# A change to a kernel

A Trainium2 kernel in raw Bass. Each change is traced through the code before it is run; then its result is given, and at the end why.

## The inputs

From the reference program:

~~~python
D_MODEL = 2048
BATCH = 1
SEQ = 256
DEPTH = 1
CHUNK = 64
N_MIXERS = 2
N_RWKV = (DEPTH + N_MIXERS - 1) // N_MIXERS
N_MAMBA = DEPTH // N_MIXERS
RWKV_HEAD = 64
RWKV_HEADS = D_MODEL // RWKV_HEAD
LORA_DECAY = 96
LORA_ICLR = 96
LORA_VALUE = 64
LORA_GATE = 256
GN_EPS = 64e-5
SSM_INNER = 2 * D_MODEL
SSM_HEAD = 64
SSM_HEADS = SSM_INNER // SSM_HEAD
SSM_GROUPS = 8
SSM_HPG = SSM_HEADS // SSM_GROUPS
SSM_STATE = 128
SSM_CONV = 4
SSM_BC = SSM_GROUPS * SSM_STATE
SSM_CONV_DIM = SSM_INNER + 2 * SSM_BC
SSM_PROJ = SSM_INNER + SSM_CONV_DIM + SSM_HEADS
FFN_HIDDEN = 5504
FFN_CONV = 3
RMS_EPS = 1e-6
N_MOD = 6
ATTN_WIDTH = D_MODEL // 2
HEAD_DIM = 64
N_Q_HEADS = ATTN_WIDTH // HEAD_DIM
N_KV_HEADS = 2
GROUP = N_Q_HEADS // N_KV_HEADS
KV_WIDTH = N_KV_HEADS * HEAD_DIM
WINDOW = 128
BLOCK = 128
RNN_WIDTH = D_MODEL - ATTN_WIDTH
RNN_HEAD_DIM = 128
N_RNN_HEADS = RNN_WIDTH // RNN_HEAD_DIM
MIX_WIDTH = ATTN_WIDTH + RNN_WIDTH
D_FF = 4 * D_MODEL
EPS = 1e-6
def setup_inputs(seed=0):
    out = dict(first_inputs(seed))
    for name, value in second_inputs(seed + 1).items():
        if name != "x":
            out[name + "_2"] = value
    return out
def setup_inputs(seed=0):
    import zlib
    import numpy as np
    out = dict(_drawn_inputs(seed))
    spreads = {}
    factors = {'rwkv_w1': 3.418,
     'rwkv_w2': 3.391,
     'rwkv_a0': 2.79,
     'rwkv_ln_b': 8.0,
     'ffn_conv_b': 8.0,
     'rnn_lb_logits_2': 8.0,
     'rnn_norm_gain_2': 2.827,
     'attn_sinks_2': 2.728,
     'attn_out_gain_2': 3.177}
    for name, (base, spread) in spreads.items():
        noise = np.random.default_rng([zlib.crc32(name.encode()), seed]).standard_normal(out[name].shape)
        drawn = base * np.exp(spread * noise) if base else spread * noise
        out[name] = jnp.asarray(drawn.astype(out[name].dtype))
    for name, factor in factors.items():
        out[name] = (out[name] * factor).astype(out[name].dtype)
    return out
~~~

## The kernel

This version passes the check below. Parts that the changes do not touch are left out, as marked.

~~~python
from contextlib import ExitStack
import numpy as np
import concourse.bass as bass
from concourse import mybir
ALU = mybir.AluOpType
ACT = mybir.ActivationFunctionType
AX = mybir.AxisListType.X
F32 = mybir.dt.float32
FR = mybir.dt.float32r
U32 = mybir.dt.uint32
P = 128
T = 256
# ... lines 13 to 40 left out
    at, out = 0, {}
# ... lines 42 to 48 left out
    def up(self, name, by=1):
        self[name] = self.get(name, 0) + by
        return self[name]
class Steps:
    def __init__(self, sem, names):
        self.sem, self.n = sem, len(names)
        self.place = {name: i + 1 for i, name in enumerate(names)}
    def __call__(self, b, name):
        return self.sem, b * self.n + self.place[name]
# ... lines 58 to 63 left out
class Gemm:
    def __init__(self, groups, tile0):
        self.groups, self.tile0 = groups, tile0
        self.first, self.end = groups[0][0]["number"], groups[-1][-1]["number"] + 1
# ... lines 68 to 72 left out
def two_blocks(nc, A):
    ctx = ExitStack()
    with ctx:
        def sem(name):
            return ctx.enter_context(nc.semaphore("s_" + name))
        def sb(stack, name, shape, dt=F32):
            return stack.enter_context(nc.sbuf_tensor(name, shape, dt))
# ... lines 80 to 90 left out
        def plan_gemm(W, segments, k_tiles):
            groups = []
            for segs in segments:
                width = sum(n for _, n in segs) * P
                chunks = []
                for k in range(0, len(k_tiles), 4):
                    ks = k_tiles[k:k + 4]
                    parts, at = [], 0
                    for first, n in segs:
                        src = W[ks[0] * P:(ks[-1] + 1) * P, first * P:(first + n) * P].rearrange(
# ... lines 101 to 116 left out
        g_o = plan_gemm(wo_, quads, list(range(ND)))
# ... lines 118 to 154 left out
        end_s = len(stream)
        for n, c in enumerate(flat(g_o)):
# ... lines 157 to 171 left out
        for gm in [g_r, g_k, g_v, g_o] + [x for p in g_f for x in p] + [g_p, g_o2] + [x for p in g_m for x in p]:
            if gm in (g_r, g_o, g_f[0][0], g_p, g_o2):
# ... lines 174 to 178 left out
                tile_bank.append(b)
                tile_before.append(in_bank.get(b))
                in_bank[b] = i
        s_first, s_x0, s_l1 = sem("first"), sem("x0"), sem("l1")
        s_raw = [sem(f"raw{i}") for i in range(RAWN)]
        s_wh, s_wl, s_used, s_tile = sem("wh"), sem("wl"), sem("used"), sem("tile")
        s_evh, s_acc, s_ev = sem("evh"), sem("acc"), sem("ev")
        s_adp, s_row, s_rowc = sem("adp"), sem("row"), sem("rowc")
        s_ada, s_adamm, s_mod = sem("ada"), sem("adamm"), sem("mod")
        s_bar = sem("bar")
        s_sc, s_bt, s_ga, s_gb = sem("sc"), sem("bt"), sem("ga"), sem("gb")
        s_sq, s_sp, s_sqmm, s_rt, s_rst = sem("sq"), sem("sp"), sem("sqmm"), sem("rt"), sem("rst")
        s_nm, s_h, s_pad, s_sh, s_mix, s_lora, s_lo = (
            sem("nm"), sem("h"), sem("pad"), sem("sh"), sem("mix"), sem("lora"), sem("lo"))
        s_xh, s_xl = sem("xh"), sem("xl")
        s_rs, s_xn, s_pm, s_pg, s_um = sem("rs"), sem("xn"), sem("pm"), sem("pg"), sem("um")
        s_utz, s_ut, s_cv, s_cv1, s_cv2, s_sl, s_gv = (
            sem("utz"), sem("ut"), sem("cv"), sem("cv1"), sem("cv2"), sem("sl"), sem("gv"))
        s_fh, s_fl = sem("fh"), sem("fl")
        s_y0, s_y1, s_y2 = sem("y0"), sem("y1"), sem("y2")
        s_m64, s_lw0, s_lw1, s_z0 = sem("m64"), sem("lw0"), sem("lw1"), sem("z0")
        s_di, s_kdd, s_kz, s_kd, s_vtp, s_vt, s_mk = (
            sem("di"), sem("kdd"), sem("kz"), sem("kd"), sem("vtp"), sem("vt"), sem("mk"))
# ... lines 202 to 208 stand in the diff
        zA = Steps(sem("zA"), "sq lg rs ln".split())
        zV = Steps(sem("zV"), "mean nrm add out".split())
        tP = Steps(sem("tP"), [f"{x}{lv}" for lv in range(6) for x in "wtq" if x != "t" or 0 < lv < 5])
        tV = Steps(sem("tV"), [f"{x}{lv}" for lv in range(6) for x in "wtq" if x != "t" or lv < 5])
        sP = Steps(sem("sP"), "u0 t0 s0 y0 u1 t1 s1 y1 u2 t2 s2 y2 u3 t3 y3".split())
        sA = Steps(sem("sA"), "r0 r1 r2 r3 y1".split())
        sV = Steps(sem("sV"), "u0 stt0 sd0 st0 u1 stt1 sd1 st1 u2 stt2 sd2 u3".split())
        halves_of = [f"L{n}_{i}" for n in range(8) for i in range(2)]
        gP = Steps(sem("gP"), "d0 d1 L0_0 L0_1 it0 it1".split() + halves_of[2:]
                   + "o0 o1 n0 o2 n1 o3 n2 n3 b0 b1 b2 b3".split())
        gA = Steps(sem("gA"), "lb f q g cq1 ck1 it0 it1".split()
                   + [f"{x}{n}" for n in range(2, 7) for x in ("cq", "ck")] + "L5_0 L5_1 cq7 ck7".split()
                   + "L6_0 L6_1 L7_0 L7_1 sq0 sq1 sq2 sq3 rt".split())
        gV = Steps(sem("gV"), "lb0 lb2 lb3 lbr lb4 lb5 ff ky fq e1 d0 d1 q1 k1".split()
                   + [x for n in range(MASKED) for x in (f"L{n}_0", f"L{n}_1", f"e{n + 2}", f"q{n + 2}", f"k{n + 2}")]
                   + "q7 k7 og0 og1 og2 og3 rs rc fin0 fin1 fin2 fin3".split())
        hP = Steps(sem("hP"), "sc tr av".split())
        hA = Steps(sem("hA"), "ex pr pt".split())
        hV = Steps(sem("hV"), "ss mx nm dn rc".split())
        def ada_half_no(number, k):
            return number + 1 if number < EARLY else EARLY + 2 * (number - EARLY) + k + 1
        def ada_done(number):
            return ada_half_no(number, 1)
        chunk_done, n_used = {}, 0
        for gm in [g_r, g_k, g_v, g_o] + [x for p in g_f for x in p] + [g_p, g_o2] + [x for p in g_m for x in p]:
# ... lines 234 to 241 left out
        V = sb(ctx, "V", [P, NVEC])
# ... lines 243 to 256 left out
        pair_yu = ctx.enter_context(nc.psum_tensor("ps45", [P, 2, 512], F32))
        banks += [pair_yu[:, 0, :], pair_yu[:, 1, :]]
        banks += [ctx.enter_context(nc.psum_tensor(f"ps{i}", [P, 512], F32)) for i in range(6, 8)]
        RAW, ACC, WH, WL = {}, {}, {}, {}
        def raw_ring(stack, tag):
            RAW[tag] = sb(stack, f"RAW{tag}", [P, DEPTH[tag], 2048])
            if tag in "asb":
                ACC[tag] = sb(stack, f"ACC{tag}", [P, 1 if tag == "b" else 2, 1024])
        def weight_rings(stack, tag):
            WH[tag] = sb(stack, f"WH{tag}", [P, WN, 2048], FR)
            WL[tag] = sb(stack, f"WL{tag}", [P, WN, 2048], FR)
        st_a = ExitStack()
        HV = sb(st_a, "HV", [P, ND, T + 1])
        TH = sb(st_a, "TH", [96, T])
        AL = sb(st_a, "AL", [96, T])
        SG = sb(st_a, "SG", [P, 2, T])
        K = sb(st_a, "K", [P, ND, T])
        W2 = sb(st_a, "W2", [96, 256])
        A2 = sb(st_a, "A2", [96, 256])
        st_raw = ExitStack()
        raw_ring(st_raw, "a")
        st_r = ExitStack()
        XA = sb(st_r, "XA", [P, ND, 2 * T], FR)
        weight_rings(st_r, "a")
# ... lines 281 to 287 stand in the diff
        TS = sb(st_s, "TS", [P, 8, 64])
        WS = sb(st_s, "WS", [P, 8, 64])
        QSS = [sb(st_s, f"QS{q}", [P, 8, 64]) for q in range(2)]
        ST = sb(st_s, "ST", [P, 2, 64])
        STT = XX[:, 3, 0:P].rearrange("p (i n) -> p i n", i=2)
        SD = sb(st_s, "SD", [P, 2, 128])
# ... lines 294 to 299 stand in the diff
        RS = RST[:, :].rearrange("p (m n) -> p m n", m=4)
        Y1s = [MX[:, 2 * q:2 * q + 2, :].rearrange("p i t -> p (i t)") for q in range(2)]
        Y2 = XX[:, 0:2, :].rearrange("p i t -> p (i t)")
        st_f = ExitStack()
        FA = sb(st_f, "FA", [P, 15, 2 * T], FR)
        UT = sb(st_f, "UT", [P, 4, T + 2])
        CVR = sb(st_f, "CVR", [P, 4, T])
        st_f.close()
        st_c = ExitStack()
        PJ = sb(st_c, "PJ", [P, NP_, T])
        st_b = ExitStack()
        raw_ring(st_b, "b")
        XB = sb(st_b, "XB", [P, ND, 2 * T], FR)
        weight_rings(st_b, "b")
        st_b.close()
        st_e = ExitStack()
        KY = sb(st_e, "KY", [P, 8, T])
        FQ = sb(st_e, "FQ", [P, 8, T])
        AM = sb(st_e, "AM", [P, 16, P])
        IT = sb(st_e, "IT", [P, 16, P])
        AU = sb(st_e, "AU", [P, 8, P])
        HN = sb(st_e, "HN", [P, 16])
        st_e.close()
# ... lines 323 to 452 left out
        ROUND = [("a", "z"), ("a", "a"), ("e", "m1"), ("a", "n"), ("e", "v"), ("p", "w"), ("a", "bt0"),
                 ("a", "bt1"), ("a", "g0"), ("a", "g1"), ("a", "g2"), ("a", "g3"), ("e", "g"), ("a", "bb"),
                 ("a", "bv")]
        READER = {"z": (aA, "s1"), "a": (aA, "a1"), "n": (aV, "max"), "bt0": (aA, "bkt0"),
                  "bt1": (aA, "bkt1"), "g0": (aV, "gm0"), "g1": (aV, "gm1"), "g2": (aV, "gm2"), "g3": (aV, "gm3"),
                  "bb": (aV, "bo"), "bv": (aA, "uv1"), "m1": (zV, "mean"), "v": (zA, "lg"),
# ... lines 459 to 474 left out
        def a_bank(b, name):
            return side_bank["a", b, name]
# ... lines 477 to 519 left out
        def g8(x):
            return x.rearrange("p (m n) -> p m n", m=8)
        AT_STATS = {(1, 0): (0, 1, 2), (1, 1): (3, 4, 5), (2, 0): (6, 7)}
        first_banks = [tile_bank[g_o2.tile0 + t] for t in range(4)]
        o_banks = [banks[b][:, :] for b in range(7) if b not in first_banks]
        b_banks = o_banks + [banks[7][:, :]]
        f_uses = []
        for (a, a_end), (f1, f2) in zip(thirds, g_f):
            for g, chunks in enumerate(f1.groups):
                i0 = a + 2 * g
                f_uses.append((i0, min(2, a_end - i0)))
        ring_of = [("a", 0, end_r, None), ("s", end_r, end_s, (s_bar, 4)), ("b", end_s, end_p, (s_bar, 8)),
                   ("d", end_p, end_m, (s_tile, g_p.tile_end))]
        def tag_of(i):
            return next(tag for tag, lo, hi, _ in ring_of if lo <= i < hi)
        def acc_of(tag, piece):
            return ACC[tag][:, 0 if tag == "b" else piece % 2, :]
        slot_of, landed, seen = [], [], [0] * RAWN
        for tag, lo, hi, _ in ring_of:
            for i in range(lo, hi):
                slot = (i - lo) % DEPTH[tag]
                slot_of.append(slot)
                seen[slot] += 16 * len(stream[i]["parts"])
# ... lines 543 to 551 stand in the diff
                            sp.wait_ge(s_ada, ada_done(old["number"]))
                            if old["number"] < EARLY:
                                sp.wait_ge(s_adp, old["number"] + 1)
                        else:
                            sp.wait_ge(s_wl, old["number"] + 1)
                    for dst, src in stream[i]["parts"]:
                        sp.dma_start(dst(RAW[tag], slot_of[i]), src).then_inc(s_raw[slot_of[i]], 16)
            for q in range(4):
                sp.wait_ge(s_xn, 3 * ND + 4 * q + 4)
                sp.dma_start(A["out"][:, 4 * q:4 * q + 4, :], X[:, 4 * q:4 * q + 4, :]).then_inc(s_out, 16)
            sp.wait_ge(s_out, 64)
        def tensor_program(pe):
            tally = Tally()
            at = [0]
            last7 = [None]
            def take7():
                if last7[0] is not None:
                    pe.wait_ge(*last7[0])
            def early_half(i):
                item = stream[i]
                piece, kc = item["piece"], item["kc"]
                if kc == 0 and piece == 1:
                    take7()
# ... lines 575 to 582 left out
            def early_rows(piece):
                pe.wait_ge(s_ada, ada_done(8 * piece + 7))
# ... lines 585 to 589 left out
            def early_column(piece):
# ... lines 591 to 596 left out
                mm.then_inc(s_adamm, 1)
# ... lines 598 to 608 left out
            def walk_to(end):
                while at[0] < end:
# ... lines 611 to 614 left out
                    elif item["kind"] == "ada" and item["kc"] == 7:
                        piece = item["piece"]
                        pe.wait_ge(s_ada, ada_done(item["number"]))
# ... lines 618 to 621 left out
                        mm.then_inc(s_adamm, 1)
                        last7[0] = (s_mod, piece + 1)
            def walk(number):
                walk_to(place[number] + 1)
# ... lines 626 to 637 left out
            def rms(stage, n, first=0):
                for j in range(first, n):
# ... lines 640 to 693 left out
            def side(r):
                b = r + 1 if r < 7 else None
                e = r - 2 if r > 1 else None
                if b is not None:
# ... lines 698 to 704 left out
                    mm.then_inc(aP.sem, 1)
# ... lines 706 to 709 left out
                    mm.then_inc(aP.sem, 1)
# ... lines 711 to 714 left out
                if b is not None:
                    pe.wait_ge(*aA(b, "sq"))
                    pe.matmul(take("a", b, "n")[:, :], blk, kp[:, :], start=True, stop=True).then_inc(aP.sem, 1)
                yield
                if e is not None:
                    pe.wait_ge(*zA(e, "sq"))
                    pe.matmul(take("e", e, "v")[:, :], blk, Y2, start=True, stop=True).then_inc(zP.sem, 1)
                yield
                if r in (2, 4, 6, 8):
                    piece = 5 + r // 2
                    bank = take("p", r, "w")
                    pe.wait_ge(s_ada, ada_done(8 * piece + 7))
# ... lines 727 to 729 left out
                    mm.then_inc(s_adamm, 1)
                yield
                yield
                if b is not None:
                    pe.wait_ge(*aV(b, "bk"))
                    for gg in range(2):
# ... lines 736 to 738 left out
                        mm.then_inc(aP.sem, 1)
                    yield
                    pe.wait_ge(*aV(b, "ar0"))
                    for gg in range(2):
                        bank = [take("a", b, f"g{2 * gg + h}") for h in range(2)]
                        for m in range(4):
                            for h in range(2):
# ... lines 746 to 748 left out
                                if m == 3:
                                    mm.then_inc(aP.sem, 1)
                        yield
                if e is not None:
                    pe.wait_ge(s_lw1, 16 * e + 16)
                    bank = take("e", e, "g")
                    for i in range(2):
                        for k in range(2):
                            mm = pe.matmul(bank[:, i * T:(i + 1) * T], G2[:, k, i * P:(i + 1) * P], SG[:, k, :],
                                           start=(k == 0), stop=(k == 1))
                    mm.then_inc(zP.sem, 1)
                if b is not None:
                    pe.wait_ge(*aV(b, "bo1"))
                    pe.matmul(take("a", b, "bb")[:, :], blk, BO[:, :], start=True, stop=True).then_inc(aP.sem, 1)
                    bank = take("a", b, "bv")
# ... lines 764 to 766 left out
                    mm.then_inc(aP.sem, 1)
                yield
            def stage_t(b):
                GM, QS = sets[b % 3]["GM"], QSS[b % 2]
                pe.wait_ge(*aV(b, "gm3"))
                if b:
                    pe.wait_ge(*tV(b - 1, "q5"))
                for lv in range(6):
                    if lv:
                        pe.wait_ge(*tV(b, f"t{lv - 1}"))
# ... lines 777 to 782 left out
                    pe.wait_ge(*tV(b, f"w{lv}"))
                    if lv:
                        pe.wait_ge(*tV(b, f"q{lv - 1}"))
# ... lines 786 to 797 left out
            def stage_s(b):
# ... lines 799 to 801 left out
                pe.wait_ge(*aA(b, "uv1"))
                pe.wait_ge(*aG(b, "zu"))
                pe.wait_ge(*aV(b, "gm3"))
                for c in range(4):
# ... lines 806 to 819 left out
                    mm.then_inc(sP.sem, 1)
                    yield
                    pe.wait_ge(*sA(b, f"r{c}"))
                    if c == 0:
                        pe.wait_ge(*tV(b, "q5"))
# ... lines 825 to 829 left out
                    mm.then_inc(sP.sem, 1)
                    yield
                    pe.wait_ge(*sV(b, f"u{c}"))
                    if c < 3:
                        pe.wait_ge(*aA(b, "bkt1"))
# ... lines 835 to 839 left out
                        mm.then_inc(sP.sem, 1)
# ... lines 841 to 849 left out
                    mm.then_inc(sP.sem, 1)
                    yield
            def heads():
                for n in range(66):
# ... lines 854 to 871 left out
                    if n % 4 == 1 and h:
# ... lines 873 to 878 left out
                        bo = banks[7]
                        pe.matmul(bo[o, 0:P], VT[:, 0, d], PT[:, sl, 0:P], start=True, stop=True)
                        pe.matmul(bo[o, P:2 * P], VT[:, 0, d], PT[:, sl, P:2 * P], start=True, stop=False)
                        pe.matmul(bo[o, P:2 * P], VT[:, 1, d], PT[:, sl, 2 * P:3 * P], start=False,
# ... lines 883 to 913 left out
            def hgrn():
# ... lines 915 to 953 left out
                for step in range(5):
# ... lines 955 to 965 left out
                    if step:
                        pe.wait_ge(*gA(0, f"sq{step - 1}"))
# ... lines 968 to 1029 left out
            at[0] = end_s
            barrier(pe, tally)
            lim = g_p.end
            gemm(g_o, xb, lambda k: (s_xl, split_at["o"] + k + 1), lim, hook=stat_behind("o"))
# ... lines 1034 to 1048 left out
            for f1, f2 in g_m:
                first, final = f1 is g_m[0][0], f2 is g_m[-1][1]
                gemm(f1, xd, lambda k: (s_xl, split_at["m"] + k + 1), lim, stage="m" if first else None)
# ... lines 1052 to 1055 left out
        def scalar_program(act):
            tally = Tally()
            at = [0]
            def walk(number):
                while at[0] <= place[number]:
                    i = at[0]
                    item = stream[i]
                    at[0] += 1
                    if item["kind"] == "w":
                        n, size, tag = item["number"], item["size"], tag_of(i)
                        act.wait_ge(*landed[i])
                        if n >= WN:
                            act.wait_ge(*chunk_done[n - WN])
                        act.activation(WH[tag][:, n % WN, 0:size], RAW[tag][:, slot_of[i], 0:size],
                                       ACT.Copy).then_inc(s_wh, 1)
# ... lines 1071 to 1075 left out
            def root(stage):
                act.wait_ge(s_sqmm, sum_end[stage])
                act.activation(rst(stage), banks[7][:, 0:T], ACT.Sqrt, scale=1.0 / (P * n_sq[stage]),
# ... lines 1079 to 1084 left out
            def squared(stage, gm, j, n_pg):
# ... lines 1086 to 1088 left out
                act.activation(R[:, j, :], R[:, j, :], ACT.Copy, scale=GB[:, j:j + 1]).then_inc(s_rs, 1)
# ... lines 1090 to 1097 left out
            def residual(stage, gm, first):
                for j in range(first, ND):
                    square_of(stage, gm, j)
                root(stage)
                for j in range(12, ND):
                    act.activation(R[:, j, :], R[:, j, :], ACT.Copy, scale=GB[:, j:j + 1]).then_inc(s_rs, 1)
            def raw_norm(stage, behind, dst, gain, first):
                for j in range(ND):
                    if j in (5, 9):
                        walk(first + j // 4 + 1)
                    act.wait_ge(s_xn, xn_at[behind] + j // 2 * 2 + 2)
                    act.activation(dst(j)[:, 0:T], X[:, j, :], ACT.Copy, scale=vec(gain, j, 1)).then_inc(s_xh, 1)
                    square(stage, j, X[:, j, :])
            def gemm(gm, limit, evac, hook=None, evac_first=()):
                for g, chunks in enumerate(gm.groups):
                    for ci, ch in enumerate(chunks):
                        walk(min(ch["number"] + 2, limit - 1))
# ... lines 1115 to 1149 left out
            def prenorm(stage, dst, scale, bias, first):
                for j in range(ND):
                    if j in (8, 12):
                        walk(first + j // 4)
                    i = (mx_at[stage] + j) % 4
                    act.wait_ge(s_nm, nm_at[stage] + j + 1)
                    act.activation(MX[:, i, :], MX[:, i, :], ACT.Identity, scale=scale(j),
# ... lines 1157 to 1159 left out
            def side(r):
                b = r + 1 if r < 7 else None
                e = r - 2 if r > 1 else None
                if b is not None:
                    s, j0 = sets[b % 3], 2 * b
                    BKT, UV = s["BKT"], s["UV"]
                    if b:
                        act.wait_ge(*aV(b - 1, "bo1"))
                    for i in range(2):
                        a = act.activation(b2(kk)[:, i, :], K[:, j0 + i, :], ACT.Copy, scale=vec("rwkv_k_k", j0 + i, 1))
                    a.then_inc(aA.sem, 1)
                    act.wait_ge(*aA(b, "kk"))
                    act.activation(kp[:, :], kk[:, :], ACT.Square).then_inc(aA.sem, 1)
                    act.wait_ge(*aP(b, "z"))
                    for i in range(2):
                        a = act.activation(b2(sig)[:, i, :], a_bank(b, "z")[:, i * T:(i + 1) * T], ACT.Sigmoid,
                                           bias=vec("rwkv_w0", j0 + i, 1))
                    a.then_inc(aA.sem, 1)
                    act.wait_ge(*aP(b, "a"))
                    for i in range(2):
                        a = act.activation(b2(a_)[:, i, :], a_bank(b, "a")[:, i * T:(i + 1) * T], ACT.Sigmoid,
                                           bias=vec("rwkv_a0", j0 + i, 1))
                    a.then_inc(aA.sem, 1)
                yield
                if e is not None:
# ... lines 1185 to 1207 stand in the diff
                    act.activation(Y2, e_bank(e, "v")[:, :], ACT.Ln, scale=1.0 / 64, bias=cst("eps_head")).then_inc(
                        zA.sem, 1)
                    act.wait_ge(*zA(e, "lg"))
                    act.activation(Y2, Y2, ACT.Exp, scale=-0.5).then_inc(zA.sem, 1)
                yield
                yield
                if e is not None:
                    y, k0 = Y1s[e % 2], 2 * e
                    act.wait_ge(*zV(e, "nrm"))
                    for i in range(2):
                        yi = y[:, i * T:(i + 1) * T]
                        a = act.activation(yi, yi, ACT.Identity, scale=vec("rwkv_ln_w", k0 + i, 1),
                                           bias=vec("rwkv_ln_b", k0 + i, 1))
                    a.then_inc(zA.sem, 1)
                yield
                if b is not None:
                    if b > 2:
                        act.wait_ge(*sP(b - 3, "y3"))
                    for gg in range(2):
                        act.wait_ge(*aP(b, f"bt{gg}"))
                        act.activation(BKT[:, 4 * gg:4 * gg + 4, :], b4(a_bank(b, f"bt{gg}")),
                                       ACT.Copy).then_inc(aA.sem, 1)
                    yield
                    yield
                    yield
                    bvv = b4(a_bank(b, "bv"))
                    act.wait_ge(*aP(b, "bv"))
                    act.activation(UV[0:64, :, 0, :], bvv[0:64], ACT.Copy)
                    act.activation(UV[64:128, :, 1, :], bvv[64:128], ACT.Copy).then_inc(aA.sem, 1)
                yield
            def stage_s(b):
                for c in range(4):
# ... lines 1240 to 1242 left out
                    act.wait_ge(*sP(b, f"u{c}"))
# ... lines 1244 to 1247 left out
                act.wait_ge(*sP(b, "y3"))
# ... lines 1249 to 1252 left out
            def heads():
                for n in range(66):
                    h = n // 4
                    sl = h % 2
                    if n % 4 == 0 and h < 16:
                        sm = SM[:, h, :]
                        act.wait_ge(*hV(h, "nm"))
                        act.activation(SS[:, sl, 0:128], SS[:, sl, 0:128], ACT.Exp, bias=sm[:, 0:1],
                                       accum_out=sm[:, 2:3])
                        act.activation(SS[:, sl, 128:384], SS[:, sl, 128:384], ACT.Exp, bias=sm[:, 1:2],
                                       accum_out=sm[:, 3:4])
                        act.activation(sm[:, 4:6], sm[:, 0:2], ACT.Exp,
                                       bias=vec("attn_sinks_2", h, 1)).then_inc(hA.sem, 1)
                    if n % 4 == 1:
                        if h < 16:
                            sm = SM[:, h, :]
                            act.wait_ge(*hV(h, "rc"))
                            act.activation(SS[:, sl, 0:128], SS[:, sl, 0:128], ACT.Copy, scale=sm[:, 6:7])
                            act.activation(SS[:, sl, 128:384], SS[:, sl, 128:384], ACT.Copy,
                                           scale=sm[:, 7:8]).then_inc(hA.sem, 1)
# ... lines 1273 to 1281 left out
            def gained(j):
                act.wait_ge(s_nm, nm_at["at"] + j + 1)
                act.activation(R[:, j, :], MX[:, (mx_at["at"] + j) % 4, :], ACT.Copy,
                               scale=vec("attn_out_gain_2", j, 1)).then_inc(s_h, 1)
            def beside_p():
                slots = heads()
                def hook(g, ci, ch):
# ... lines 1289 to 1300 left out
                    if g == 6 and ci == 1:
                        act.wait_ge(*gV(0, "lb2"))
                        act.activation(LB[:, :, 1:3], LB[:, :, 1:3], ACT.Exp).then_inc(gA.sem, 1)
# ... lines 1304 to 1320 left out
            def hgrn():
# ... lines 1322 to 1358 left out
                walk(g_o2.first)
                copies(4)
                copies(5)
                walk(g_o2.first + 1)
# ... lines 1363 to 1387 left out
                act.wait_ge(*gV(0, "rs"))
                act.activation(HN[:, :], HN[:, :], ACT.Sqrt).then_inc(gA.sem, 1)
                walk(g_o2.first + 2)
# ... lines 1391 to 1398 left out
            def h_tile(j):
                act.wait_ge(s_gb, 1 + j // 8)
                act.wait_ge(s_nm, nm_at["x"] + j + 1)
                act.activation(HV[:, j, 1:T + 1], MX[:, mx_no("x", j) % 4, :], ACT.Identity, scale=GA[:, j:j + 1],
# ... lines 1403 to 1411 left out
            h_tile(0)
            h_tile(1)
            for j in range(6):
                if j == 4:
                    row_copy(2)
                h_tile(j + 2)
                xa_hi("r", j)
            walk(0)
            xa_hi("r", 6)
            walk(1)
            row_copy(3)
            xa_hi("r", 7)
            h_tile(8)
            h_tile(9)
            for j in range(8, ND):
                if j in (10, 13):
                    walk(2 + j // 13)
                if j < ND - 2:
                    h_tile(j + 2)
                xa_hi("r", j)
            gemm(g_r, g_v.end, evac_to(to_r), mix_hook("k"), evac_first=(3,))
            gemm(g_k, g_v.end, evac_to(to_k), mix_hook("v"), evac_first=(3,))
            gemm(g_v, g_v.end, evac_to(to_v))
# ... lines 1435 to 1445 stand in the diff
            act.wait_ge(s_gb, 3)
            prenorm("f", xb, lambda j: GA[:, j:j + 1], lambda j: MOD[:, 48 + j:48 + j + 1], g_f[0][0].first)
            n_ut, n_val, group, f2_end = 0, 0, 0, None
            act.wait_ge(s_utz, 1)
            for f1, f2 in g_f:
                for g, chunks in enumerate(f1.groups):
                    for ch in chunks:
                        walk(min(ch["number"] + 2, lim - 1))
                    i0, nt = f_uses[group]
                    group += 1
                    for t in range(2 * nt):
                        i, u = f1.base[g] + t, (n_ut + t) % 4
                        act.wait_ge(s_tile, i + 1)
                        if n_ut + t >= 4:
                            act.wait_ge(s_cv2, n_ut + t - 3)
                        act.activation(UT[:, u, 2:T + 2], banks[tile_bank[i]][:, 0:T], ACT.Copy).then_inc(s_evh, 1)
                    if n_val:
                        act.wait_ge(s_fl, n_val)
                    for t in range(2 * nt):
                        i, u = f1.base[g] + t, (n_ut + t) % 4
                        tile = i0 + t if t < nt else NF + i0 + t - nt
                        act.wait_ge(s_ev, i + 1)
                        act.activation(CVR[:, u, :], UT[:, u, 2:T + 2], ACT.Identity,
                                       scale=V[:, cwo + 172 + tile:cwo + 172 + tile + 1],
# ... lines 1470 to 1487 left out
            raw_norm("p", "f2", xb, "mix_pre_gain_2", g_p.first)
# ... lines 1489 to 1497 left out
            raw_norm("m", "o2", xd, "mlp_pre_gain_2", g_m[0][0].first)
            n_um, f2_end = 0, None
            for f1, f2 in g_m:
                for g, chunks in enumerate(f1.groups):
                    for ch in chunks:
                        walk(min(ch["number"] + 2, lim - 1))
# ... lines 1504 to 1521 left out
        def vector_program(dve):
# ... lines 1523 to 1525 left out
            def ada_finish(now=None):
                while unread and (now is None or unread[0][1] + 3 <= now):
                    piece = unread.pop(0)[0]
                    dve.wait_ge(s_adamm, piece + 1)
# ... lines 1530 to 1532 left out
            def ada_half(i, k):
# ... lines 1534 to 1538 left out
                if j:
                    dve.wait_ge(s_ada, ada_half_no(stream[i]["number"], k) - 1)
                    dve.scalar_tensor_tensor(out=acc, in0=src, scalar=SC[:, j:j + 1], in1=acc, op0=ALU.mult,
                                             op1=ALU.add).then_inc(s_ada, 1)
                else:
                    if piece > 1:
                        dve.wait_ge(s_adamm, piece if tag == "b" else piece - 1)
                    dve.tensor_scalar(acc, src, SC[:, j:j + 1], None, ALU.mult).then_inc(s_ada, 1)
# ... lines 1547 to 1564 left out
            def walk(number):
                walk_to(place[number] + 1)
# ... lines 1567 to 1577 left out
            def gemm(gm, limit, evac, hook=None, evac_first=()):
                for g, chunks in enumerate(gm.groups):
                    for ci, ch in enumerate(chunks):
# ... lines 1581 to 1585 left out
                        walk(min(ch["number"] + 2, limit - 1))
# ... lines 1587 to 1599 left out
            def accumulate(gm, g, first, end):
                for t in range(first, end):
# ... lines 1602 to 1655 left out
            def residual(stage, lo=None, first=None):
                rms(stage)
                for jj in range(8 + (2 if lo else 1)):
# ... lines 1659 to 1668 left out
                    if lo and jj in (4, 6):
                        walk(first + jj // 2)
                    if lo and jj > 1:
                        lo(2 * jj - 4)
                        lo(2 * jj - 3)
            def raw_lo(stage, dst, gain):
                def lo(j):
# ... lines 1676 to 1679 left out
                return lo
            def prenorm(stage, dst, first):
                rms(stage)
                def lo(j):
# ... lines 1684 to 1686 left out
                for j in range(ND + 2):
# ... lines 1688 to 1690 left out
                        dve.tensor_tensor(MX[:, u % 4, :], X[:, j, :], RST[:, :], ALU.mult).then_inc(s_nm, 1)
                    if j > 1:
                        lo(j - 2)
                    if j in (10, 14):
                        walk(first + j // 4)
            def split_all(stage, dst):
                for j in range(ND):
                    dve.wait_ge(s_xh, split_at[stage] + j + 1)
                    dve.tensor_tensor(dst(j)[:, T:2 * T], R[:, j, :], dst(j)[:, 0:T].bitcast(F32),
                                      ALU.subtract).then_inc(s_xl, 1)
            def side(r):
                b = r + 1 if r < 7 else None
                e = r - 2 if r > 1 else None
                yield
                if e is not None:
                    y, k0 = Y1s[e % 2], 2 * e
                    dve.wait_ge(*zP(e, "m1"))
                    dve.scalar_tensor_tensor(out=y, in0=e_bank(e, "m1")[:, :], scalar=-1.0 / 64, in1=y, op0=ALU.mult,
                                             op1=ALU.add).then_inc(zV.sem, 1)
                if b is not None:
                    s, j0 = sets[b % 3], 2 * b
                    AR, GM, BO, DM, DC = s["AR"], s["GM"], s["BO"], s["DM"], s["DC"]
                    dve.wait_ge(*aA(b, "s1"))
# ... lines 1714 to 1724 stand in the diff
                                      blk[:, None, 0:128:64].to_broadcast([P, 8, 2]), ALU.mult)
                    dve.tensor_copy(DC[:, :, None], ends)
                    if b > 2:
                        dve.wait_ge(*sP(b - 3, "y3"))
                    dve.tensor_tensor(AR[:, :, 64:128], R[:, j0:j0 + 2, :].rearrange("p i (c t) -> p (i c) t", c=4),
                                      b8(pp), ALU.mult).then_inc(aV.sem, 1)
                yield
                if b is not None:
                    dve.wait_ge(*aA(b, "rs"))
                    dve.tensor_tensor(kk[:, :], kk[:, :], sig[:, :], ALU.mult).then_inc(aV.sem, 1)
                if r in (2, 4, 6, 8):
                    piece = 5 + r // 2
                    dve.wait_ge(s_adamm, piece + 1)
                    dve.tensor_tensor(MOD[:, 8 * piece:8 * piece + 8], side_bank["p", r, "w"][:, 0:8],
                                      BT[:, 8 * piece:8 * piece + 8], ALU.add).then_inc(s_mod, 1)
                yield
                if b is not None:
                    dve.wait_ge(*aA(b, "pm"))
                    dve.wait_ge(*aV(b, "kkn"))
                    dve.scalar_tensor_tensor(out=AR[:, :, 0:64], in0=b8(kk), scalar=-1.0, in1=b8(pm), op0=ALU.mult,
                                             op1=ALU.mult).then_inc(aV.sem, 1)
                    dve.wait_ge(*aG(b, "ka"))
                    dve.wait_ge(*aA(b, "cu"))
                    if b:
                        dve.wait_ge(*aP(b - 1, "g3"))
                    dve.tensor_tensor(bkv[:, :, 1:3, :], halves(sig), halves(cum), ALU.mult).then_inc(aV.sem, 1)
                    dve.wait_ge(*aG(b, "kp"))
                    dve.tensor_tensor(bkv[:, :, 0:4:3, :], halves(kp), halves(cum), ALU.mult).then_inc(aV.sem, 1)
                if e is not None:
                    dve.wait_ge(*zA(e, "rs"))
# ... lines 1755 to 1759 left out
                if b is not None:
                    if e is not None:
                        dve.wait_ge(*zV(e, "add"))
                    for i in range(2):
                        d = dve.scalar_tensor_tensor(out=b2(BO)[:, i, :], in0=R[:, j0 + i, :],
                                                     scalar=vec("rwkv_r_k", j0 + i, 1), in1=b2(kp)[:, i, :],
                                                     op0=ALU.mult, op1=ALU.mult)
                    d.then_inc(aV.sem, 1)
                    yield
                    for gg in range(2):
                        yield
                        for h in range(2):
                            dve.wait_ge(*aP(b, f"g{2 * gg + h}"))
                            dve.tensor_tensor(GM[:, 8 * gg + h:8 * gg + 8:2, :], b4(a_bank(b, f"g{2 * gg + h}")),
                                              gmask[:, None, :].to_broadcast([P, 4, 128]), ALU.mult).then_inc(aV.sem, 1)
# ... lines 1775 to 1779 left out
                if b is not None:
                    dve.wait_ge(*aP(b, "bb"))
                    dve.tensor_tensor(b2(BO), b2(a_bank(b, "bb")), HV[:, j0:j0 + 2, 1:T + 1],
                                      ALU.mult).then_inc(aV.sem, 1)
                yield
            def stage_t(b):
                QS = QSS[b % 2]
                wide = istack[:, None, None, :].to_broadcast([P, 2, 4, 64])
                for lv in range(6):
# ... lines 1789 to 1791 left out
                    dve.tensor_tensor(two4(WS), pair_all(pair_wt), mask, ALU.mult).then_inc(tV.sem, 1)
                    if lv == 0:
                        dve.wait_ge(*tV(b, "w0"))
                        dve.tensor_tensor(two4(TS), two4(WS), wide, ALU.add).then_inc(tV.sem, 1)
                    yield
                    if 0 < lv < 5:
                        dve.wait_ge(*tP(b, f"t{lv}"))
                        dve.tensor_tensor(two4(TS), pair_all(pair_wt), two4(TS), ALU.add).then_inc(tV.sem, 1)
                    dve.wait_ge(*tP(b, f"q{lv}"))
                    if lv == 0 and b > 1:
                        dve.wait_ge(*sP(b - 2, "y3"))
                    dve.tensor_tensor(two4(QS), pair_all(pair_q), two4(QS) if lv else wide,
                                      ALU.add).then_inc(tV.sem, 1)
                yield
            def stage_s(b):
# ... lines 1807 to 1809 left out
                for c in range(4):
# ... lines 1811 to 1815 left out
                    dve.wait_ge(*sP(b, f"t{c}"))
# ... lines 1817 to 1819 left out
                    if c < 3:
                        dec = s["DC"][:, c:8:4, None].to_broadcast([P, 2, 64])
                        dm = s["DM"][:, c:8:4, :, None].to_broadcast([P, 2, 2, 64])
                        dve.wait_ge(*sP(b, f"s{c}"))
# ... lines 1824 to 1828 left out
                        dve.wait_ge(*sP(b, f"y{c}"))
# ... lines 1830 to 1971 left out
            def hgrn():
# ... lines 1973 to 1980 left out
                def lo(j):
# ... lines 1982 to 1984 left out
                def gated(step):
                    o = R[:, 8 + 2 * step:10 + 2 * step, :]
                    dve.wait_ge(*gA(0, f"sq{step}"))
# ... lines 1988 to 1995 left out
                walk(g_o2.first)
                for j in range(4):
                    lo(j)
                gated(0)
                for step in range(1, 4):
                    if step < 3:
                        lo(2 + 2 * step)
                        lo(3 + 2 * step)
# ... lines 2004 to 2008 left out
                walk(g_o2.first + 1)
# ... lines 2010 to 2014 left out
                for j in range(8, ND):
                    lo(j)
# ... lines 2017 to 2021 left out
            walk_to(8)
            root("x")
            walk_to(17)
            ada_finish()
            first_gain(0)
            dve.wait_ge(s_rst, rms_no["x"] + 1)
            x_normed(0)
            x_normed(1)
            for j in range(8):
                walk_to(WINDOW[j])
                first_mixes(j)
            ada_finish()
            first_gain(1)
            for j in range(8, ND):
                if j in (10, 13):
                    walk(2 + j // 13)
                first_mixes(j)
            xa_lo("r", ND - 1)
            gemm(g_r, g_v.end, evac_to(to_r), mix_hook("k"), evac_first=(3,))
            gemm(g_k, g_v.end, evac_to(to_k), mix_hook("v"), evac_first=(3,))
            gemm(g_v, g_v.end, evac_to(to_v))
            ada_finish()
            barrier(dve, tally)
# ... lines 2045 to 2053 stand in the diff
            dve.wait_ge(s_mod, 6)
            gates(vec("norm_mix_post"), MOD[:, 32:48])
            gemm(g_o, lim, evac_to(to_r))
            residual("o")
            dve.wait_ge(s_mod, 10)
            dve.tensor_scalar(GA[:, :], MOD[:, 64:80], 1.0, None, ALU.add).then_inc(s_ga, 1)
            dve.wait_ge(s_ga, 3)
            dve.tensor_tensor(GA[:, :], GA[:, :], vec("norm_ffn_pre"), ALU.mult).then_inc(s_gb, 1)
            prenorm("f", xb, g_f[0][0].first)
            n_ut, n_val, group = 0, 0, 0
            for f1, f2 in g_f:
                for g, chunks in enumerate(f1.groups):
                    for ch in chunks:
                        walk(min(ch["number"] + 2, lim - 1))
                    i0, nt = f_uses[group]
                    group += 1
                    for t in range(2 * nt):
                        i, u = f1.base[g] + t, (n_ut + t) % 4
                        dve.wait_ge(s_evh, tally.up("evh"))
                        dve.tensor_tensor(UT[:, u, 2:T + 2], banks[tile_bank[i]][:, T:2 * T], UT[:, u, 2:T + 2],
                                          ALU.add).then_inc(s_ev, 1)
                    for t in range(2 * nt):
                        u = (n_ut + t) % 4
                        y = CVR[:, u, :]
# ... lines 2078 to 2102 left out
            residual("f2", raw_lo("p", xb, "mix_pre_gain_2"), g_p.first)
# ... lines 2104 to 2114 left out
            residual("o2", raw_lo("m", xd, "mlp_pre_gain_2"), g_m[0][0].first)
            n_um = 0
            for f1, f2 in g_m:
                for g, chunks in enumerate(f1.groups):
                    for ch in chunks:
                        walk(min(ch["number"] + 2, lim - 1))
# ... lines 2121 to 2145 left out
        def gpsimd_program(pool):
# ... lines 2147 to 2164 left out
            def load_g(b):
                src = A["rwkv_g2"][0, :, 256 * b:256 * b + 256].rearrange("(i p) n -> p i n", p=P)
                pool.dma_start(G2[:, :, :], src).then_inc(s_lw1, 16)
            def side(r):
                b = r + 1 if r < 7 else None
                e = r - 2 if r > 1 else None
                if b is not None:
                    j0, UV = 2 * b, sets[b % 3]["UV"]
                    if b < 7:
                        pool.wait_ge(*aP(b, "a"))
                        load_wa(b + 1)
                    pool.wait_ge(*aV(b, "cum"))
                    pool.tensor_tensor(pm[:, :], cum[:, :], sig[:, :], ALU.subtract).then_inc(aG.sem, 1)
                    pool.wait_ge(*aA(b, "kp0"))
                    pool.tensor_tensor(b2(kp), K[:, j0:j0 + 2, :], b2(kp), ALU.mult).then_inc(aG.sem, 1)
                    pool.wait_ge(*aV(b, "kkn"))
                    pool.tensor_tensor(sig[:, :], kk[:, :], a_[:, :], ALU.mult).then_inc(aG.sem, 1)
                    if b > 2:
                        pool.wait_ge(*sP(b - 3, "y3"))
                    pool.wait_ge(*aG(b, "ka"))
                    pool.memset(UV[64:128, :, 0, :], 0.0).then_inc(aG.sem, 1)
                    pool.wait_ge(*aG(b, "zu0"))
                    pool.memset(UV[0:64, :, 1, :], 0.0).then_inc(aG.sem, 1)
# ... lines 2188 to 2233 left out
        at, n = COFF[name]
# ... lines 2235 to 2292 left out
~~~

## The check

Each version is built for the chip and then run in the instruction-level simulator with its race detector on. The run must end, and the outputs must be finite and agree with the reference within bounds. A version can fail by a data race, a semaphore race, a deadlock, NaN or inf, wrong values, a read of memory that it has not written, or a refusal by the build. The simulator fills memory that was never written with NaN and refuses most reads of bytes that still belong to an earlier tile.

## Change 1, to the kernel above

~~~diff
--- before.py
+++ after.py
@@ -202,7 +202,7 @@
         s_ps, s_at = sem("ps"), sem("at")
         s_out, s_pn = sem("out"), sem("pn")
         aP = Steps(sem("aP"), "z a n bt0 bt1 g0 g1 g2 g3 bb bv".split())
-        aA = Steps(sem("aA"), "kk sq s1 a1 pp pm cu kp0 lg rs bkt0 bkt1 uv1".split())
+        aA = Steps(sem("aA"), "kk sq s1 a1 lg pp pm cu rs kp0 bkt0 bkt1 uv1".split())
         aV = Steps(sem("aV"), "cum max ar1 kkn ar0 bk1 bk bo1 gm0 gm1 gm2 gm3 bo".split())
         aG = Steps(sem("aG"), "pm kp ka zu0 zu".split())
         zP = Steps(sem("zP"), "m1 v g".split())
@@ -281,7 +281,6 @@
         st_r.close()
         st_raw.close()
         st_s = ExitStack()
-        G2 = sb(st_s, "G2", [P, 2, 256])
         M64 = XX[:, 2, :]
         sig, cum, pm, pp, a_, kk, kp = [sb(st_s, f"b{i}", [P, 512]) for i in range(7)]
         BK = sb(st_s, "BK", [P, 8, 128])
@@ -294,6 +293,7 @@
         sets = [{n: sb(st_s, f"{n}{q}", shape) for n, shape in (
             ("AR", [P, 8, 128]), ("GM", [P, 16, 128]), ("BKT", [P, 8, 128]), ("UV", [P, 4, 2, 128]),
             ("BO", [P, 512]), ("DM", [P, 8, 2]), ("DC", [P, 8]))} for q in range(3)]
+        G2 = sb(st_s, "G2", [P, 2, 256])
         raw_ring(st_s, "s")
         st_s.close()
         st_a.close()
@@ -543,9 +543,19 @@
                 landed.append((s_raw[slot], seen[slot]))
         def sync_program(sp):
             for tag, lo, hi, free in ring_of:
-                if free:
+                if free and tag != "b":
                     sp.wait_ge(*free)
                 for i in range(lo, hi):
+                    if tag == "b" and i == lo:
+                        sp.wait_ge(s_ada, ada_done(8 * 9 + 7))
+                        sp.wait_ge(*aP(7, "bv"))
+                        sp.wait_ge(*aA(7, "uv1"))
+                        sp.wait_ge(*aV(7, "bo"))
+                        sp.wait_ge(*aG(7, "zu"))
+                    if tag == "b" and i == lo + 1:
+                        sp.wait_ge(*tV(7, "q5"))
+                    if tag == "b" and i == lo + 2:
+                        sp.wait_ge(*free)
                     if i >= lo + DEPTH[tag]:
                         old = stream[i - DEPTH[tag]]
                         if old["kind"] == "ada":
@@ -1185,23 +1195,20 @@
                     act.wait_ge(*zV(e, "mean"))
                     act.activation(Y2, Y1s[e % 2], ACT.Square).then_inc(zA.sem, 1)
                 if b is not None:
-                    act.wait_ge(*aV(b, "cum"))
+                    act.wait_ge(*aV(b, "max"))
+                    act.activation(kp[:, :], kp[:, :], ACT.Ln).then_inc(aA.sem, 1)
                     act.activation(pp[:, :], cum[:, :], ACT.Exp, scale=-KAPPA).then_inc(aA.sem, 1)
                     act.wait_ge(*aG(b, "pm"))
                     act.activation(pm[:, :], pm[:, :], ACT.Exp, scale=-KAPPA).then_inc(aA.sem, 1)
                     act.activation(cum[:, :], cum[:, :], ACT.Exp, scale=KAPPA).then_inc(aA.sem, 1)
-                    act.wait_ge(*aP(b, "n"))
-                    act.wait_ge(*aA(b, "a1"))
+                    act.wait_ge(*aA(b, "lg"))
+                    act.activation(sig[:, :], kp[:, :], ACT.Exp, scale=-0.5).then_inc(aA.sem, 1)
+                    act.wait_ge(*aA(b, "rs"))
                     for i in range(2):
                         a = act.activation(b2(kp)[:, i, :], b2(a_)[:, i, :], ACT.Identity,
                                            scale=vec("rwkv_k_a", j0 + i, 1), bias=OMKA[:, j0 + i:j0 + i + 1])
                     a.then_inc(aA.sem, 1)
                 yield
-                if b is not None:
-                    act.wait_ge(*aV(b, "max"))
-                    act.activation(sig[:, :], sig[:, :], ACT.Ln).then_inc(aA.sem, 1)
-                    act.wait_ge(*aA(b, "lg"))
-                    act.activation(sig[:, :], sig[:, :], ACT.Exp, scale=-0.5).then_inc(aA.sem, 1)
                 yield
                 if e is not None:
                     act.wait_ge(*zP(e, "v"))
@@ -1435,11 +1442,16 @@
             barrier(act, tally)
             weave(side(-1))
             for r in range(10):
+                if r == 9:
+                    act.wait_ge(*sP(5, "y3"))
+                    walk(g_o.first + 1)
                 weave(stage_s(r - 1) if 0 < r < 9 else None, side(r))
             barrier(act, tally)
             lim = g_p.end
             for j in range(ND):
                 act.activation(XB[:, j, 0:T], R[:, j, :], ACT.Copy).then_inc(s_xh, 1)
+                if j == 7:
+                    walk(g_o.first + 2)
             gemm(g_o, lim, evac_to(to_r, "o"), squared_behind("o", g_o, 1))
             residual("o", g_o, 15)
             rms("f", [X[:, j, :] for j in range(ND)], lambda j: (s_xn, xn_at["o"] + j // 2 * 2 + 2))
@@ -1714,11 +1726,10 @@
                     for i in range(2):
                         d = dve.tensor_tensor_scan(b2(cum)[:, i, :], M64, b2(sig)[:, i, :], 0.0, ALU.mult, ALU.add)
                     d.then_inc(aV.sem, 1)
+                    dve.wait_ge(*aP(b, "n"))
+                    dve.tensor_scalar(kp[:, :], a_bank(b, "n")[:, :], 1e-24, None, ALU.max).then_inc(aV.sem, 1)
                 yield
                 if b is not None:
-                    dve.wait_ge(*aP(b, "n"))
-                    dve.wait_ge(*aG(b, "pm"))
-                    dve.tensor_scalar(sig[:, :], a_bank(b, "n")[:, :], 1e-24, None, ALU.max).then_inc(aV.sem, 1)
                     ends = b8(pp)[:, :, 63:64]
                     dve.wait_ge(*aA(b, "pp"))
                     dve.tensor_tensor(DM[:, :, :], ends.to_broadcast([P, 8, 2]),
@@ -2045,9 +2056,13 @@
             dve.wait_ge(s_m64, 16)
             weave(side(-1))
             for r in range(10):
+                if r == 9:
+                    at[0] = end_s
+                    dve.wait_ge(s_ada, ada_done(8 * 9 + 7))
+                    dve.wait_ge(s_adamm, 10)
+                    walk(g_o.first + 1)
                 weave(stage_t(r) if r < 8 else None, stage_s(r - 1) if 0 < r < 9 else None, side(r),
                       ada_round(r) if r < 8 else None)
-            at[0] = end_s
             barrier(dve, tally)
             lim = g_p.end
             split_all("o", xb)
~~~

### Trace

1. Hunks, in order.
- `aA` steps are renumbered: lg becomes 5, rs 9, kp0 10.
- G2 (2048 bytes per partition) moves from the front of `st_s` to behind `sets`.
- SP may issue the first two "b" loads before `(s_bar, 8)`.
- ACT section 1 takes over Ln and Exp, with kp as scratch and sig as the result. Its old section is removed, as are the waits `aP n` and `aA a1`.
- ACT walks `g_o.first + 1` at r == 9 and `+ 2` at j == 7.
- DVE `max` moves one section earlier and writes kp. Its wait on `aG pm` goes.
- DVE sets `at[0] = end_s` at r == 9, waits twice and walks two chunks.

2. Do the counts match the issue order? ACT now increments kk, sq, s1, a1, then Ln (lg), pp, pm, cu, then Exp (rs), then kp0, then bkt0, bkt1, uv1. That is the new list word for word. DVE issues cum, max, ar1, kkn, which is the unchanged `aV` list. The counts are exact.

3. kp as scratch. ACT writes the square into kp (sq) and PE reads it for "n". DVE waits `aP(b, "n")` and then overwrites kp, so PE's read is over, and sq precedes it. ACT's Ln waits `aV(b, "max")`, and Exp waits `aA(b, "lg")`. The Identity that rewrites kp waits `aA(b, "rs")`, so Exp has finished reading. Round b-1's use of kp ends in bo1, which ACT awaits at its section 0 by `act.wait_ge(*aV(b - 1, "bo1"))`.

4. Is sig overwritten too early? Its readers are the DVE scan (cum) and Pool's `cum - sig`. The max wait lies beyond cum on one ordered count, and `act.wait_ge(*aG(b, "pm"))` stands before Exp. The dropped a1 wait for `a_` is covered, since rs = 9 exceeds a1 = 4 on the same semaphore. The dropped `aP n` wait is implied by max. DVE's dropped `aG pm` guarded sig, which it no longer writes there. kkn waits rs, so it sees the new sig. pp's readers of round b-1 (DM, DC, ar1) precede `max(b)`.

5. Can the earlier DVE wait on "n" form a cycle? DVE issues stage_t slot 1, stage_s slot 1, then side section 1: mean, cum, wait n. PE must reach n without a later DVE result. Printed PE code has n directly before v and the ada matmul. Lines 711 to 714 have room for the m1 guard, wait, matmul and one yield, which puts n in section 1; the yield itself is not printed. ACT already waited for both `aP n` and DVE's cum in its section 1, so PE's n was already needed at that depth.
PE before section 1 needs tV w0, which DVE issues in slot 1, ahead of its side section 1. Later levels come in later slots. If n's bank waits for m1's reader, that is `zV mean`, issued by DVE before max. n itself waits only sq, from ACT section 0. No cycle shows.
`side(-1)` runs alone with e None: z, a, n, then cum, max and Ln follow directly.

6. Where do the early loads land? Offsets count from the start of `st_a`. HV 16448, TH 1024, AL 1024, SG 2048, K 16384, W2 1024 and A2 1024 end at 38976. The seven b tiles now run 38976 to 53312: sig 38976, cum 41024, pm 43072, pp 45120, a_ 47168, kk 49216, kp 51264. BK runs to 57408, TS to 59456, WS to 61504, QS to 65600, ST to 66112, SD to 67136. Each set is 22624 bytes: set 0 to 89760, set 1 to 112384, set 2 to 135008. G2 is 135008 to 137056.
NP_ is unseen. With 8 q, 2 kv and 4 times 8 recurrent tiles it would be 42, which puts RAWb at 43008. Slot 0 is then 43008 to 51200 (cum's tail, pm, pp, a_, most of kk), and slot 1 is 51200 to 59392 (kk's tail, kp, BK, nearly all of TS).

7. Are those bytes dead? The last users for b = 7 are PE through bv, ACT through uv1, DVE through bo and Pool through zu, all awaited before item lo. TS needs stage_t(7) finished; `tV(7, "q5")` stands before item lo + 1. With NP_ = 34, slot 0 would cover K's tail, W2, A2, sig and nearly all of cum, whose uses also end by those waits. Item lo + 2 waits for the barrier.

8. Can the new increments on `s_raw` satisfy an older wait? The SP wait for ada 79 means that every "s" item has been consumed, and consumption follows its landed wait. The first "b" increments therefore come after all older waits on those slots. This closes.

9. ACT writes WH during r == 9. Four chunks in each of four groups for g_r, g_k and g_v give g_o.first = 48. The gemm prefetch of +2 fits WN = 3, so the chunks take slots 0 and 1. With DEPTH["b"] = 4: 43008 + 32768 + ACC 4096 + XB 32768 = 112640. Slots 0 and 1 end at 129024, inside set 2 only. Set 2's last b is 5, and `sP(5, "y3")` is awaited. BO of set 2 is last read by e = 5 at r = 7; ACT's wait for `zV(6, "nrm")` at r = 8 follows `add` of 5. Set 1, still live for e = 7, ends at 112384, below WH.
DEPTH and WN are left out. A depth of 3 would put WH over set 1, but the chosen waits name set 2.

10. G2 is read by PE for e = 7 at r = 9. It lies at 135008 to 137056, within WH slot 2 (129024 to 137216). That slot is written by the `+ 2` walk, after the barrier. The early walk does not reach it.

11. DVE writes WL slots 0 and 1, 137216 to 153600, over RAWs and possibly ACCs. `ada_done(79)` covers DVE's own reads and `s_adamm` 10 covers PE's reads of ACC. PE gives the tenth at r = 8 (piece 9), before anything that DVE does at r == 9, so the wait ends.

12. Does the early walk hang? ACT needs items lo and lo + 1; SP issues them on events of rounds 6 and 7. DVE waits for ACT's s_wh, and ACT depends there on no r == 9 DVE work. If an ada item sat between the first two g_o chunks, the second would be lo + 2 and would wait for the barrier, a deadlock. Lines 157 to 171 are left out and nothing printed shows such an item; the gate at exactly lo + 2 fits two adjacent weights. ACT's own walk skips the ada items of "s".

13. The `+ 2` walk at j == 7 needs RAWb slot 2, loaded after all four engines arrive. Slot 2 of WH was last used by chunk 47, finished in g_v. DVE's `split_all` consumes s_xh in unchanged order, so nothing is held for ever.

14. Engine rules: `max` reads fp32 PSUM as its one tensor input and writes SBUF, as before. The arithmetic is unchanged, and G2 adds no bytes in total.

15. No fault was found. The riskiest access is the early WH and WL write beside e = 7; the layout sum, `sP(5, "y3")` and `s_adamm` 10 close it, subject to the unseen depths and stream order. The forecast is a pass.

Verdict before the run: it passes the check (chance of passing: 77 in 100).

### Result

The version passed the check.

## Why change 1 passed

A near version failed with a semaphore race:

~~~text
SemaphoreRace: DVE (I-6824) waits for semaphore $103 s_raw0 >= 640, which can be met by SP (I-332) (incremented it to 640) and also by SP (I-339) (incremented it to 656): on hardware the wait may pass after either.
~~~

From that version to this one:

~~~diff
--- before.py
+++ after.py
@@ -548,4 +548,5 @@
                 for i in range(lo, hi):
                     if tag == "b" and i == lo:
+                        sp.wait_ge(s_ada, ada_done(8 * 9 + 7))
                         sp.wait_ge(*aP(7, "bv"))
                         sp.wait_ge(*aA(7, "uv1"))
~~~

The riskiest point is that ring "b" reuses the `s_raw` semaphores of ring "s". `landed` holds absolute counts from one running `seen`, and every part of a load adds 16 to `s_raw[slot_of[i]]`. Before the change, `(s_bar, 8)` kept the first "b" load behind all consumers of "s".

The early path replaces that barrier. For item `lo`, the `aP`, `aA`, `aV` and `aG` waits for b = 7 come from `side(6)`, while DVE still runs `ada_round(r)` for r = 7. They prove that the scratch tiles are free, but not that DVE has passed its last waits on the ada loads.

`sp.wait_ge(s_ada, ada_done(8 * 9 + 7))` proves it. `ada_done(79)` counts the second half of the last chunk of piece 9, the last piece consumed in the rounds. `ada_half` increments `s_ada` on the instructions that read the loaded slot, so the count follows the landed wait, which stands in lines left out.

The near version lacks only this line. Its message shows DVE waiting for `s_raw0 >= 640` with SP able to raise the count to 640 or 656. The 656 increment is the first "b" load: item `lo` takes slot 0, hence `s_raw0`, and the added line, which holds back only item `lo` and what follows it, removes the fault. The deciding rule is the checker's, shown in the message. The Trainium skill's DMA page gives the chip's reason: two DMAs in flight on one semaphore can fill each other's count, so a wait may pass before the data has landed.

The trace in hindsight. The forecast was right. Step 8 decided it: it names the ada 79 wait as what puts the first "b" increments after all older waits on those slots, and the near version fails without exactly that line. The recount agrees: `st_a` 38976 bytes, one set 22624, sets end 135008, RAWb slot 0 43008 to 51200, WH slots 0 and 1 112640 to 129024, g_o.first 48.

Steps 6 and 9 rested on unseen NP_, DEPTH and WN; step 5 on an unseen yield; step 12 on an unseen stream order. The pass settles the doubts about a deadlock and about WH lying over set 1 for the checker; it does not confirm the assumed constants themselves.

To carry over. When a DMA prefetch is moved ahead of a barrier and reuses a ring's cumulative slot semaphores, check that the issuing queue first waits for the consumer of the last older load, or for the older loads counted on that semaphore to land, as well as for the destination bytes to be free.
